# A change to a kernel

A Trainium2 kernel in Tile. Each change is traced through the code before it is run; then its result is given, and at the end why.

## The inputs

From the reference program:

~~~python
D_MODEL = 1024
BATCH = 1
SEQ = 1024
DEPTH = 1
CHUNK = 64
Q_BLOCK = 128
GMLP_BLOCK = 128
A_GROUPS = 4
A_GDIM = 64
A_WIDTH = A_GROUPS * A_GDIM
B_HEADS = 4
B_QK_DIM = 64
B_V_DIM = 2 * B_QK_DIM
B_WIDTH = B_HEADS * B_V_DIM
C_HEADS = 4
C_HEAD_DIM = 64
C_WIDTH = C_HEADS * C_HEAD_DIM
IDX_HEADS = 8
IDX_DIM = 32
TOPK_MAX = 256
MIX_WIDTH = A_WIDTH + B_WIDTH + C_WIDTH
FFN_HIDDEN = -(-8 * D_MODEL // (3 * 256)) * 256
OFF_A_U = 0
OFF_A_V = OFF_A_U + A_WIDTH
OFF_B_Q = OFF_A_V + A_WIDTH
OFF_B_K = OFF_B_Q + B_HEADS * 2 * B_QK_DIM
OFF_B_V = OFF_B_K + B_HEADS * 2 * B_QK_DIM
OFF_C_Q = OFF_B_V + B_WIDTH
OFF_C_K = OFF_C_Q + C_WIDTH
OFF_C_V = OFF_C_K + C_WIDTH
OFF_I_Q = OFF_C_V + C_WIDTH
OFF_I_K = OFF_I_Q + IDX_HEADS * IDX_DIM
OFF_I_W = OFF_I_K + IDX_DIM
IN_WIDTH = OFF_I_W + IDX_HEADS
DEEPNORM_ALPHA = (2 * DEPTH) ** 0.25
DEEPNORM_BETA = (8 * DEPTH) ** -0.25
LN_EPS = 1e-5
MIX_WIDTH_2 = D_MODEL
SB_WIDTH = D_MODEL // 2
SB_HEADS = 8
N_MOD = 6
EPS = 1e-6
def setup_inputs(seed=0):
    out = dict(first_inputs(seed))
    for name, value in second_inputs(seed + 1).items():
        if name != "x":
            out[name + "_2"] = value
    return out
def setup_inputs(seed=0):
    import zlib
    import numpy as np
    out = dict(_drawn_inputs(seed))
    spreads = {}
    factors = {'gmlp_b_s': 3.491,
     'gmlp_ln_g': 7.781,
     'gmlp_ln_b': 33.21,
     'lam_q1': 161.04,
     'lam_k2': 161.362,
     'diff_subln_g': 3.305,
     'ln2_b': 2.735,
     'b_cond_2': 3.582,
     'lam_k1': 3.887}
    for name, (base, spread) in spreads.items():
        noise = np.random.default_rng([zlib.crc32(name.encode()), seed]).standard_normal(out[name].shape)
        drawn = base * np.exp(spread * noise) if base else spread * noise
        out[name] = jnp.asarray(drawn.astype(out[name].dtype))
    for name, factor in factors.items():
        out[name] = (out[name] * factor).astype(out[name].dtype)
    return out
~~~

## The kernel

This version passes the check below. Parts that the changes do not touch are left out, as marked.

~~~python
import math
from itertools import chain
from contextlib import ExitStack
import concourse.bass as bass
import concourse.tile as tile
from concourse import mybir
from concourse._compat import with_exitstack
F32 = mybir.dt.float32
F32R = mybir.dt.float32r
BF16 = mybir.dt.bfloat16
F16 = mybir.dt.float16
I32 = mybir.dt.int32
U32 = mybir.dt.uint32
AF = mybir.ActivationFunctionType
OP = mybir.AluOpType
AX = mybir.AxisListType
PSUM = bass.MemoryType.PSUM
DRAM = bass.MemoryType.DRAM
S = 1024
D = 1024
P = 128
NB = S // P
KT = D // P
# ... lines 24 to 27 left out
LAM_INIT = 0.8 - 0.6 * math.exp(-0.3 * 0)
LN_EPS = 1e-5
RMS_EPS = 1e-6
BIG = 1.0e30
FMAX = 3.0e38
@with_exitstack
def two_blocks(ctx: ExitStack, tc: tile.TileContext, a, dbg=None):
    nc = tc.nc
    V, A, T, G, DMA = nc.vector, nc.scalar, nc.tensor, nc.gpsimd, nc.sync
    dbg = dbg or {}
    cst = ctx.enter_context(tc.tile_pool(name="cst", bufs=1))
    strm = ctx.enter_context(tc.tile_pool(name="strm", bufs=1))
    sml = ctx.enter_context(tc.tile_pool(name="sml", bufs=4))
    ps = ctx.enter_context(tc.tile_pool(name="ps", bufs=2, space=PSUM))
    dr = ctx.enter_context(tc.tile_pool(name="dr", bufs=1, space=DRAM))
    def pool(name, side="left"):
# ... lines 44 to 49 stand in the diff
        t = cst.tile(shape, dtype, name=name)
        DMA.dma_start(t, a[name] if src is None else src)
        return t
    def ps_mm(n, name="pmm"):
        t = ps.tile([P, 512], F32, tag="mm", name=name)
        return t[:, :n]
    def ps_tr():
        return ps.tile([P, 4, P], F32, tag="tr", name="ptr")
    def ps_lg():
        return ps.tile([P, 2, 512], F32, tag="lg", name="plg")
    def soon():
        return tc.high_priority(offset=4000)
    def split(hi, lo, src, hi_eng="act", lo_eng="dve"):
        if hi_eng == "act":
            A.copy(hi, src)
        else:
            V.tensor_copy(hi, src)
        eng = V if lo_eng == "dve" else G
        eng.tensor_tensor(lo, src, hi.bitcast(F32), op=OP.subtract)
    def load_split(src, shape, hi_eng="act", lo_eng="dve", alloc=slot):
        r = slot("raw", shape, F32, "raw")
        DMA.dma_start(r, src)
        h = alloc("w", shape, F32R, "wh")
        l = alloc("w", shape, F32R, "wl")
        with soon():
            split(h, l, r, hi_eng, lo_eng)
        return h, l
    def mm3(out, lh, ll, rh, rl, start, stop):
        T.matmul(out, lh, rh, start=start, stop=False)
        T.matmul(out, lh, rl, start=False, stop=False)
        T.matmul(out, ll, rh, start=False, stop=stop)
    def rsqrt(v, n):
        y = sml.tile([P, n], F32, tag=f"rs{n}", name="rs_y")
        t = sml.tile([P, n], F32, tag=f"rt{n}", name="rs_t")
        V.tensor_single_scalar(t.bitcast(I32), v.bitcast(I32), 1, op=OP.logical_shift_right)
        V.tensor_scalar(y.bitcast(I32), t.bitcast(I32), -1.0, 1597463007.0, op0=OP.mult, op1=OP.add)
        V.tensor_single_scalar(v, v, -0.5, op=OP.mult)
        for _ in range(3):
            if n == 1:
                V.scalar_tensor_tensor(t, y, v, y, op0=OP.mult, op1=OP.mult)
            else:
                V.tensor_tensor(t, y, y, op=OP.mult)
                V.tensor_tensor(t, t, v, op=OP.mult)
            V.scalar_tensor_tensor(y, t, 1.5, y, op0=OP.add, op1=OP.mult)
        return y
    def row(t, src):
        DMA.dma_start(t, src.partition_broadcast(P))
        return t
    p1, p1_done = pool("p1")
    xpool, x_done = pool("xpool", "right")
    xh, xl = [], []
    def load_x(k):
        r = slot("raw", [P, S], F32, "raw_x")
        DMA.dma_start(r, a["xT"][:, k, :])
        h = xpool.tile([P, S], F32R, name=f"xh{k}")
        l = xpool.tile([P, S], F32R, name=f"xl{k}")
        split(h, l, r)
        xh.append(h)
        xl.append(l)
    U0N = 296
    wu0 = []
    for i, (k0, nk) in enumerate(((0, 3), (3, 3), (6, 2))):
        h, l = load_split(a["wu0"][:, k0:k0 + nk, :], [P, nk, U0N], hi_eng="dve", lo_eng="pool")
        wu0.append((h, l, k0, nk))
        for k in range(k0, k0 + nk):
            load_x(k)
    ident = const("ident", [P, P])
    dist = p1.tile([P, S], F32, name="dist")
    DMA.dma_start(dist, a["dist"])
    qscale = p1.tile([P, 6], F32, name="qscale")
    DMA.dma_start(qscale, a["qscale"])
    def x_at(lo, k, t, n):
        return (xl if lo else xh)[k][:, t:t + n]
    def gemm_tm(wt, tb, n, at=x_at):
        o = ps_mm(n)
        for h, l, k0, nk in wt:
            for j in range(nk):
                k = k0 + j
                T.matmul(o, at(0, k, tb * P, P), h[:, j, :], start=(k == 0), stop=False)
                T.matmul(o, at(0, k, tb * P, P), l[:, j, :], start=False, stop=False)
                T.matmul(o, at(1, k, tb * P, P), h[:, j, :], start=False, stop=(k == KT - 1))
        return o
    def load_tm(src, lo_eng="pool"):
        out = []
        for k0 in (0, 4):
            h, l = load_split(src[:, k0:k0 + 4, :], [P, 4, 256], lo_eng=lo_eng)
            out.append((h, l, k0, 4))
        return out
    def gemm_fm(wt, th, at=x_at):
        h, l = wt
        o = ps_mm(512)
        for k in range(KT):
            mm3(o, h[:, k, :], l[:, k, :], at(0, k, th * 512, 512), at(1, k, th * 512, 512), k == 0, k == KT - 1)
        return o
    qk_d = [[dr.tile([P, S], F32, name=f"qkd{u}_{i}") for i in range(4)] for u in range(6)]
    bv_d = dr.tile([P, NB, 512], F32, name="bv_d")
    cv_d = dr.tile([P, NB, 256], F32, name="cv_d")
    mix_d = dr.tile([P, NB, D], F32, name="mix_d")
    GT = dict(tag="g", bufs=6)
    kp = p1.tile([P, S], F32R, name="kp", **GT)
    iw = p1.tile([P, NB, 8], F32, name="iw")
    def u0_out(tb, o):
        cv = xpool.tile([P, 256], F32, tag="cv", bufs=1, name="cv")
        A.copy(cv, o[:, 0:256])
        DMA.dma_start(cv_d[:, tb, :], cv)
        V.tensor_single_scalar(iw[:, tb, :], o[:, 256:264], 1.0 / 16.0, op=OP.mult)
        ka = xpool.tile([P, 4, 32], F32R, tag="ka", bufs=1, name="ka")
        kin = o[:, 264:296]
        kb = kin[:, None, :].to_broadcast([P, 2, 32])
        A.copy(ka[:, 0::2, :], kb)
        V.tensor_tensor(ka[:, 1::2, :], kb, ka[:, 0::2, :].bitcast(F32), op=OP.subtract)
        pt = ps_tr()
        T.transpose(pt[:, 0, :], ka.rearrange("p a b -> p (a b)").bitcast(F32), ident)
        A.copy(kp[:, tb * P:(tb + 1) * P], pt[:, 0, :])
    lgs = [ps_lg(), ps_lg()]
    first = [ps_mm(U0N), ps_mm(U0N)] + [lgs[i // 2][:, i % 2, :U0N] for i in range(4)]
    for h, l, k0, nk in wu0:
        for j in range(nk):
            k = k0 + j
            for tb, o in enumerate(first):
                tsl = slice(tb * P, (tb + 1) * P)
                T.matmul(o, xh[k][:, tsl], h[:, j, :], start=(k == 0), stop=False)
                T.matmul(o, xh[k][:, tsl], l[:, j, :], start=False, stop=False)
                T.matmul(o, xl[k][:, tsl], h[:, j, :], start=False, stop=(k == KT - 1))
    for tb, o in enumerate(first):
        u0_out(tb, o)
    for tb in range(len(first), NB):
        u0_out(tb, gemm_tm(wu0, tb, U0N))
    wiq = load_tm(a["wiq"], lo_eng="dve")
    xi_t = p1.tile([P, 4224], F32, name="xi")
    xi = {}
    off = 0
    for blk in range(2, NB):
        L = (blk + 1) * P
        xi[blk] = xi_t[:, off:off + L]
        off += L
    def key_chunks(L):
# ... lines 187 to 217 stand in the diff
    class TopkSet:
        def __init__(self, blks, on_act):
            self.blks, self.on_act, self.n = blks, on_act, len(blks)
            t = lambda nm, dt: p1.tile([P, self.n], dt, name=f"{nm}_{blks[0]}")
            self.cand, self.nxt, self.miss = t("cand", I32), t("nxt", I32), t("miss", I32)
            self.cnt, self.neg, self.lim = t("cnt", F32), t("neg", F32), t("lim", F32)
            self.junk = tie if on_act else junk_d
            if on_act:
                self.lo, self.hi, self.keep = t("lo", I32), t("hi", I32), t("keep", F32)
        def count_dve(self, i, thr, op):
            L = (self.blks[i] + 1) * P
            V.tensor_scalar(self.junk[:, :L], xi[self.blks[i]], thr, None, op0=op, op1=OP.add,
                            accum_out=self.cnt[:, i:i + 1])
        def init(self):
            for i in range(self.n):
                self.count_dve(i, 0.0, OP.is_ge)
                L = (self.blks[i] + 1) * P
                G.memset(self.lim[:, i:i + 1], float(2 * TOPK - L if self.on_act else TOPK))
            V.tensor_single_scalar(self.neg, self.cnt, float(TOPK), op=OP.is_lt)
            V.memset(self.cand, -(1 << 30) if self.on_act else 1 << 30)
            V.memset(self.nxt, (1 << 30) - 1 if self.on_act else -1 - (1 << 30))
            V.copy_predicated(self.cand, self.neg.bitcast(U32), self.nxt)
        def bit(self, bit):
            if bit:
                V.tensor_single_scalar(self.nxt, self.cand, 1 << (bit - 1), op=OP.bitwise_xor)
            else:
                V.tensor_copy(self.nxt, self.cand)
            for i in range(self.n):
                c = self.cand.bitcast(F32)[:, i:i + 1]
                if self.on_act:
                    L = (self.blks[i] + 1) * P
                    A.activation(junk_a[:, :L], xi[self.blks[i]], AF.Sign, bias=c, accum_out=self.cnt[:, i:i + 1])
                else:
                    self.count_dve(i, c, OP.is_ge)
            V.tensor_tensor(self.miss, self.cnt, self.lim, op=OP.is_lt)
            V.scalar_tensor_tensor(self.cand, self.miss, bit, self.nxt, op0=OP.logical_shift_left, op1=OP.bitwise_xor)
        def settle(self):
            if not self.on_act:
                return
            st, nxt, lo, hi, neg = self.cand, self.nxt, self.lo, self.hi, self.neg
            V.tensor_single_scalar(st, st, -2 ** 31, op=OP.bitwise_xor)
            V.tensor_scalar(neg, neg, -2.0, 1.0, op0=OP.mult, op1=OP.add)
            V.tensor_single_scalar(lo, st, 0xFFFF, op=OP.bitwise_and)
            V.tensor_single_scalar(hi, st, -65536, op=OP.bitwise_and)
            V.tensor_tensor(nxt, lo, neg, op=OP.add)
            V.tensor_single_scalar(lo, nxt, 0xFFFF, op=OP.bitwise_and)
            V.tensor_tensor(nxt, nxt, lo, op=OP.subtract)
            V.tensor_tensor(hi, hi, nxt, op=OP.add)
            V.tensor_tensor(hi, hi, lo, op=OP.bitwise_or)
            for i in range(self.n):
                self.count_dve(i, hi.bitcast(F32)[:, i:i + 1], OP.is_ge)
            V.tensor_single_scalar(self.keep, self.cnt, float(TOPK), op=OP.is_ge)
            V.copy_predicated(st, self.keep.bitcast(U32), hi)
        def mask(self):
            thr, cnt = self.cand.bitcast(F32), self.cnt
            for i, blk in enumerate(self.blks):
                L = (blk + 1) * P
                x = xi[blk]
                gt, eq = junk_d[:, :L], tie[:, :L]
                V.tensor_scalar(gt, x, thr[:, i:i + 1], None, op0=OP.is_gt, op1=OP.add, accum_out=cnt[:, i:i + 1])
                V.tensor_scalar(cnt[:, i:i + 1], cnt[:, i:i + 1], -1.0, float(TOPK), op0=OP.mult, op1=OP.add)
                V.tensor_single_scalar(x, x, thr[:, i:i + 1], op=OP.is_equal)
                V.tensor_tensor_scan(eq, x, x, 0.0, op0=OP.add, op1=OP.bypass)
# ... lines 281 to 335 stand in the diff
            t = pl.tile([P, S], F32R, tag="qk", bufs=bufs, name=f"qk{n}")
            DMA.dma_start(t.bitcast(F32)[0:64, :], src[i0][s * 64:(s + 1) * 64, :])
            DMA.dma_start(t.bitcast(F32)[64:128, :], src[i1][s * 64:(s + 1) * 64, :])
            out.append(t)
        return out
    def logits(qk, i, mask=None):
        q2h, q2l, k2 = qk
        L = (i + 1) * P
        nch, n = key_chunks(L)
        pl = ps_lg()
        isl = slice(i * P, L)
        for j, q in enumerate((q2h, q2l)):
            for c in range(nch):
                last = j == 1 and not (mask and c == nch - 1)
                T.matmul(pl[:, c, :n], q[:, isl], k2[:, c * n:(c + 1) * n], start=(j == 0), stop=last)
        if mask:
            e = L - (nch - 1) * n
            T.matmul(pl[:, nch - 1, e - P:e], mask[0], mask[1], start=False, stop=True)
        return pl[:, :nch, :L // nch], nch
    def expo(qk, i, bias, slope):
        L = (i + 1) * P
        pl, nch = logits(qk, i)
        e = p1.tile([P, S], F32, name="e", **GT)
        mn = sml.tile([P, 1], F32, tag="mn", name="mn", bufs=8)
        l = sml.tile([P, 1], F32, tag="l", name="l", bufs=8)
        V.tensor_tensor_reduce(chunked(e[:, :L], nch), pl, chunked(bias[:, :L], nch), -slope, FMAX, OP.add, OP.min, mn)
        A.activation(e[:, :L], e[:, :L], AF.Exp, scale=-1.0, bias=mn, accum_out=l)
        return e, l
    evn = [0]
    def probs_v(e, i, vt, nd, act_of, po=None):
        pt = e.rearrange("p (b t) -> p b t", t=P)
        for q in range(0, i + 1, 4):
            n = min(4, i + 1 - q)
            tr = ps_tr()
            for j in range(n):
                T.transpose(tr[:, j, :], pt[:, q + j, :], ident)
            evn[0] += 1
            if evn[0] % act_of[1] < act_of[0]:
                A.copy(pt[:, q:q + n, :], tr[:, :n, :])
            else:
                V.tensor_copy(pt[:, q:q + n, :], tr[:, :n, :])
        po = ps_tr()[:, 0, :nd] if po is None else po(nd)
# ... lines 378 to 428 stand in the diff
        DMA.dma_start(wsT, a["wsT"])
        G.memset(wsT[64:128, :, 0:64], 0.0)
        bs = const("bs", [P, 4])
        lng, lnb = gc[:, 512:768], gc[:, 768:1024]
        row(lng, a["gmlp_ln_g"])
        row(lnb, a["gmlp_ln_b"])
        vn_d = dr.tile([P, NB, 256], F32, name="vn_d")
        for q in range(4):
            vg = xpool.tile([P, 2, 256], F32, tag="stg", bufs=4, name="vg")
            for t in range(2):
                o = gemm_tm(wv, q * 2 + t, 256)
                with soon():
                    A.activation(vg[:, t, :], o, AF.Gelu_apprx_tanh)
            v3 = vg.rearrange("p t (g c) -> p (t g) c", c=64)
            mu = sml.tile([P, 8], F32, tag="mu", name="mu")
            V.reduce_sum(mu, v3, axis=AX.X)
            V.tensor_single_scalar(mu, mu, 1.0 / 64.0, op=OP.mult)
            V.tensor_tensor(v3, v3, mu[:, :, None].to_broadcast([P, 8, 64]), op=OP.subtract)
            sq = xpool.tile([P, 8, 64], F32, tag="stg", bufs=4, name="sqv")
            A.activation(sq, v3, AF.Square)
            va = sml.tile([P, 8], F32, tag="va", name="va")
            V.reduce_sum(va, sq, axis=AX.X)
            V.tensor_scalar(va, va, 1.0 / 64.0, LN_EPS, op0=OP.mult, op1=OP.add)
            rs = rsqrt(va, 8)
            V.tensor_tensor(v3, v3, rs[:, :, None].to_broadcast([P, 8, 64]), op=OP.mult)
# ... lines 454 to 459 stand in the diff
            DMA.dma_start(vg, vn_d[:, q * 2:q * 2 + 2, :])
            ug = xpool.tile([P, 2, 256], F32, tag="stg", bufs=4, name="ug")
            for t in range(2):
                o = gemm_tm(wu, q * 2 + t, 256)
                with soon():
                    A.activation(ug[:, t, :], o, AF.Gelu_apprx_tanh)
            for g in range(4):
                o = ps_mm(P)
                T.matmul(o, wsT[:, g, :], vg[:, :, g * 64:(g + 1) * 64], start=True, stop=True)
                ugg = ug[:, :, g * 64:(g + 1) * 64]
# ... lines 470 to 494 stand in the diff
    def acc_tile(name):
        return accp.tile([P, D], F32, tag="acc", bufs=8, name=name)
    class Act:
        def __init__(self, pl, name):
            self.pl, self.name, self.t = pl, name, {}
        def half(self, th):
            if th not in self.t:
                self.t[th] = [self.pl.tile([P, KT, 512], F32R, tag="act", bufs=4, name=f"{self.name}{th}{p}")
                              for p in "hl"]
            return self.t[th]
        def __call__(self, lo, k, t, n):
            return self.t[t // 512][lo][:, k, t % 512:t % 512 + n]
        def put(self, x, tb):
            hi, lo = self.half(tb // 4)
            ts = slice(tb % 4 * P, (tb % 4 + 1) * P)
            for q in (0, 4):
                tr = ps_tr()
                for j in range(4):
                    T.transpose(tr[:, j, :], x[:, (q + j) * P:(q + j + 1) * P], ident)
                A.copy(hi[:, q:q + 4, ts], tr)
                V.tensor_tensor(lo[:, q:q + 4, ts], tr, hi[:, q:q + 4, ts].bitcast(F32), op=OP.subtract)
    def wout_all(pl, src):
        out = []
        for k in range(KT):
            r = slot("raw", [P, D], F32, "raw")
            DMA.dma_start(r, src[k])
            h = pl.tile([P, D], F32R, name=f"woh{k}")
            l = pl.tile([P, D], F32R, name=f"wol{k}")
            split(h, l, r, lo_eng="pool" if k % 2 else "dve")
            out.append((h, l))
        return out
    def norm_stats(x):
        st = sml.tile([P, 2, 6], F32, tag="bst", name="bst")
        for c in range(2):
            V.bn_stats(st[:, c, :], x[:, c * 512:(c + 1) * 512])
        mv = sml.tile([P, 2], F32, tag="mv", name="mv")
        V.bn_aggr(mv, st)
        va = sml.tile([P, 1], F32, tag="va1", name="va1")
        V.tensor_scalar_add(va, mv[:, 1:2], LN_EPS)
        return mv[:, 0:1], rsqrt(va, 1)
    def layer_norm(x, g, b, eng2):
        mu, rs = norm_stats(x)
        sh = sml.tile([P, 1], F32, tag="shift", name="shift")
        V.scalar_tensor_tensor(sh, mu, -1.0, rs, op0=OP.mult, op1=OP.mult)
        A.activation(x, x, AF.Identity, bias=sh, scale=rs)
        G.tensor_tensor(x, x, g, op=OP.mult)
        eng2.tensor_tensor(x, x, b, op=OP.add)
    junk = cst.tile([P, D], BF16, name="junk")
    def rms_scale(x):
        ss = sml.tile([P, 1], F32, tag="ss", name="ss")
        A.activation(junk, x, AF.Square, accum_out=ss)
        V.tensor_scalar(ss, ss, 1.0 / D, RMS_EPS, op0=OP.mult, op1=OP.add)
        return rsqrt(ss, 1)
    def out_proj(wo, mix_t, into, norm, put, ahead):
        mt = {0: mix_t(0)}
        for tb in range(NB + ahead):
            if tb + 1 < NB:
# ... lines 552 to 554 left out
            if tb >= NB:
                continue
            mh, ml = mt.pop(tb)
            for dh in range(2):
                dsl = slice(dh * 512, (dh + 1) * 512)
                o = ps_mm(512)
                for k in range(KT):
                    wh, wl = wo[k]
                    T.matmul(o, mh[:, k, :], wh[:, dsl], start=(k == 0), stop=False)
                    T.matmul(o, mh[:, k, :], wl[:, dsl], start=False, stop=False)
                    T.matmul(o, ml[:, k, :], wh[:, dsl], start=False, stop=(k == KT - 1))
                into(tb, dsl, o)
            norm(tb)
    def transposed(tb, nk, mh, ml):
        m = slot("raw", [P, nk * P], F32, "mixrow")
        DMA.dma_start(m, mix_d[:, tb, 0:nk * P])
        for q in range(0, nk, 4):
            tr = ps_tr()
            for j in range(4):
                T.transpose(tr[:, j, :], m[:, (q + j) * P:(q + j + 1) * P], ident)
            A.copy(mh[:, q:q + 4, :], tr)
            V.tensor_tensor(ml[:, q:q + 4, :], tr, mh[:, q:q + 4, :].bitcast(F32), op=OP.subtract)
    wop, wo_done = pool("wop")
    wo = wout_all(wop, a["w_out"])
    g1 = row(slot("w", [P, D], F32, "ln1g"), a["ln1_g"])
    b1 = row(slot("w", [P, D], F32, "ln1b"), a["ln1_b"])
    x1 = Act(actp, "x1")
    acc = [acc_tile(f"acc{i}") for i in range(NB)]
    for tb in range(NB):
        DMA.dma_start(acc[tb], a["x"][tb * P:(tb + 1) * P, :])
    def mix1(tb):
        mh = slot("w", [P, KT, P], F32R, "mixh")
        ml = slot("w", [P, KT, P], F32R, "mixl")
        transposed(tb, 8, mh, ml)
        return mh, ml
    def res1(tb, dsl, o):
        V.scalar_tensor_tensor(acc[tb][:, dsl], acc[tb][:, dsl], ALPHA, o, op0=OP.mult, op1=OP.add)
    out_proj(wo, mix1, res1, lambda tb: layer_norm(acc[tb], g1, b1, V), lambda tb: x1.put(acc[tb], tb), 2)
    wo_done.close()
    x2_d = dr.tile([S, D], F32, name="x2_d")
    x3_d = dr.tile([S, D], F32, name="x3_d")
    mod_d = dr.tile([6, D], F32, name="mod_d")
    def ffn(pl, act, wg, wu, wd, first, into, after, extra=None, nlast=3, between=None):
        def gate_up(ft, th, g, u, hh, hl, c):
            pg = ps_lg()
            for n, (wh, wl) in enumerate((g, u)):
                for k in range(KT):
                    mm3(pg[:, n, :], wh[:, k, :], wl[:, k, :], act(0, k, th * 512, 512), act(1, k, th * 512, 512),
                        k == 0, k == KT - 1)
            s = pl.tile([P, 512], F32, tag="s", bufs=2, name="silu")
            with soon():
                A.activation(s, pg[:, 0, :], AF.Silu)
# ... lines 607 to 617 left out
        def down(hs, ws, tbs, off, put, done=None):
# ... lines 619 to 633 left out
        hs, ws = [], []
        nmain = NFT - nlast
        for ft in range(nmain):
# ... lines 637 to 645 left out
            if len(hs) == 2 or ft == nmain - 1:
                down(hs, ws, range(NB), 0, first if ft < 2 else into)
                hs, ws = [], []
        if between is not None:
            ws, last = [], None
            for th in range(2):
                hs = []
# ... lines 653 to 665 left out
        else:
            hs, ws = [], []
# ... lines 668 to 715 left out
        for tb in range(th * 4, th * 4 + 4):
            x2.put(acc[tb], tb)
    def after1(tb):
        if tb == 0:
            for nm, src in (("g2", a["ln2_g"]), ("b2", a["ln2_b"]), ("gm", mod_d[1]), ("sm", mod_d[0])):
                tail[nm] = row(fpool.tile([P, D], F32, tag="rows", bufs=4, name=nm), src)
# ... lines 722 to 740 left out
    G.affine_select(out=sbm[1], in_=sbm[1], pattern=[[-1, P]], compare_op=OP.is_gt, fill=-BIG, base=0,
                    channel_multiplier=1)
    QK2, LAG, PACE = 9, 4, 0.8
    def qk2_w(u, isk, early=False):
        return load_split(a["wqk2"][2 * u + isk], [P, KT, P], alloc=early_slot if early else slot)
    def early_slot(tag, shape, dtype, name):
        return p2.tile(shape, dtype, tag="qk", bufs=QK2, name=name) if tag == "w" else slot(tag, shape, dtype, name)
    def qk2_th(u, isk, wt, th):
        sf = 1.0 if isk else 0.125
        c = slice(th * 512, (th + 1) * 512)
        sh = p2.tile([P, 512], F32R, tag="stg", bufs=4, name="stgh2")
        sl = p2.tile([P, 512], F32R, tag="stg", bufs=4, name="stgl2")
# ... lines 753 to 758 left out
    def qk2_pieces(u):
        for isk in range(2):
            wt = qk2_w(u, isk)
# ... lines 762 to 764 left out
    def v2_w(half, early=False):
# ... lines 766 to 772 left out
        for tb in tbs:
            o = gemm_tm(wt, tb, 256, x2)
            t = p2.tile([P, 256], F32, tag="stg", bufs=4, name="v2")
# ... lines 776 to 778 left out
    def v2_pieces(half):
        wt = v2_w(half)
        for tb in range(0, NB, 2):
# ... lines 782 to 785 left out
    def pool_pieces(g):
        win = 2 << g
        PW = dict(tag="pw", bufs=3)
        wt = load_split(a["wu2"][g], [P, KT, P])
        u = p2.tile([P, S], F32, name="pu", **PW)
        for th in range(2):
# ... lines 792 to 796 left out
        sh = 1
# ... lines 798 to 810 left out
        for th in range(2):
            c = slice(th * 512, (th + 1) * 512)
            ph = p2.tile([P, 512], F32R, tag="stg", bufs=4, name="ph")
            pl = p2.tile([P, 512], F32R, tag="stg", bufs=4, name="pl")
# ... lines 815 to 817 left out
            mh = p2.tile([P, 512], F32R, tag="stg", bufs=4, name="mh")
            ml = p2.tile([P, 512], F32R, tag="stg", bufs=4, name="ml")
# ... lines 820 to 832 left out
    class Lane:
        def __init__(self, s):
            self.s, self.n, self.m, self.sb = s, 0, 0, {}
            self.qk = {0: load_qk(p2, QK2, qk2_d[0], s)}
        def weights(self):
            if self.n == 4 * NB:
                return
            u, i = divmod(self.n, NB)
            L = (i + 1) * P
            pl, nch = logits(self.qk[u], i, sbm)
            sa = acc_tile("sa")
            sb = acc_tile("sb")
            A.activation(chunked(sa[:, :L], nch), pl, AF.Sigmoid, scale=-1.0)
            A.activation(chunked(sb[:, :L], nch), pl, AF.Sigmoid)
            V.tensor_tensor_scan(sa[:, :L][:, ::-1], sa[:, :L][:, ::-1], sa[:, :L][:, ::-1], 1.0,
                                 op0=OP.mult, op1=OP.bypass)
            V.tensor_tensor(sb[:, :L - 1], sb[:, :L - 1], sa[:, 1:L], op=OP.mult)
            self.sb[self.n] = sb
            if i == NB - 1 and u < 3:
                self.qk[u + 1] = load_qk(p2, QK2, qk2_d[u + 1], self.s)
            self.n += 1
        def mix(self):
            u, i = divmod(self.m, NB)
            hs = slice(self.s * 64, (self.s + 1) * 64)
            vt = unit_tile(("v", u), lambda: load_v2(u))
            po = probs_v(self.sb.pop(self.m), i, vt[:, :, hs], 64, (1, 2), ps_mm)
            ot = unit_tile(("o", u, i // 4), lambda: p2.tile([P, 4, P], F32, tag="o", bufs=2, name="o2"))
            V.tensor_copy(ot[:, i % 4, hs], po)
            if self.s == 1:
                DMA.dma_start(mix_d[:, i, u * P:(u + 1) * P], ot[:, i % 4, :])
            self.m += 1
    early = [(u, isk, qk2_w(u, isk, u == 1)) for u in range(2) for isk in range(2)]
    wv0 = v2_w(0, True)
    for th in range(2):
        if th == 1:
            put_half(1)
        for u, isk, wt in early:
            qk2_th(u, isk, wt, th)
        v2_tbs(0, wv0, range(th * 4, th * 4 + 4))
    work = chain(qk2_pieces(2), v2_pieces(1), qk2_pieces(3), *(pool_pieces(g) for g in range(4)))
    lanes = [Lane(0), Lane(1)]
    credit, wo2 = 0.0, None
    lanes[0].weights()
    for n in range(4 * NB + LAG):
        live = [ln for s, ln in enumerate(lanes) if s * LAG <= n < 4 * NB + s * LAG]
# ... lines 878 to 905 left out
        if tb not in mx:
            mx[tb] = acc_tile("mix")
# ... lines 908 to 913 left out
        V.scalar_tensor_tensor(x, x, r, gpm, op0=OP.mult, op1=OP.mult)
        V.tensor_tensor(x, x, x2r[tb], op=OP.add)
        DMA.dma_start(x3_d[tb * P:(tb + 1) * P, :], x)
        r = rms_scale(x)
        V.scalar_tensor_tensor(x, x, r, gf, op0=OP.mult, op1=OP.mult)
        G.tensor_tensor(x, x, sf, op=OP.add)
# ... lines 920 to 924 left out
        if tb not in acc2:
# ... lines 926 to 944 left out
def layout(inp):
# ... lines 946 to 959 left out
    qk = []
# ... lines 961 to 1020 left out
~~~

## The check

Each version is built for the chip and then run in the instruction-level simulator with its race detector on. The run must end, and the outputs must be finite and agree with the reference within bounds. A version can fail by a data race, a semaphore race, a deadlock, NaN or inf, wrong values, a read of memory that it has not written, or a refusal by the build. The simulator fills memory that was never written with NaN and refuses most reads of bytes that still belong to an earlier tile. Tile gives a tile its slot at its first write; tiles of one tag take their slots in the order in which the code first writes them, while other ready work may be reordered; a deadlock over slots is found when the kernel is built. The race detector takes semaphore waits and drains, with what follows from them, as order. Queue order serves between TensorE's matmuls and transposes, except in the row-tile case below; on another engine it does not order a compute instruction's write after an earlier compute instruction's read, whatever the distance. It also counts as data races, when nothing orders them, two engines on one PSUM bank and 32-partition quadrant, reads included; two matmuls from different row tiles of one tiling mode into one bank and quadrant; and two Pool instructions in which different Q7 cores both read or both write the same 16 partitions, the cores being counted from each operand's start partition. A wait on an engine's compute instruction covers its earlier compute instructions. Most reads of SBUF or PSUM bytes last written under another tensor's name are refused, padding included.

## Change 1, to the kernel above

~~~diff
--- before.py
+++ after.py
@@ -44,6 +44,7 @@
         st = ExitStack()
         return st.enter_context(tc.tile_pool(name=name, bufs=1, side=side, reuse_waits="tile")), st
     SLOTS = {"raw": 3, "w": 6}
+    TPACE, FPACE, QKC = 1.1, 0.8, 9
     def slot(tag, shape, dtype, name):
         return strm.tile(shape, dtype, tag=tag, bufs=SLOTS[tag], name=name)
     def const(name, shape, dtype=F32, src=None):
@@ -187,31 +188,6 @@
         return (1, max(L, 256)) if L <= 512 else (2, L // 2)
     def chunked(t, nch):
         return t.rearrange("p (c n) -> p c n", c=nch)
-    for blk in (7, 5, 4, 6, 3, 2):
-        L = (blk + 1) * P
-        nch, n = key_chunks(L)
-        o = gemm_tm(wiq, blk, 256)
-        qa = p1.tile([P, 8, 4, 32], F32R, name="qa", **GT)
-        qb = o.rearrange("p (h d) -> p h d", d=32)[:, :, None, :].to_broadcast([P, 8, 2, 32])
-        A.copy(qa[:, :, 0:2, :], qb)
-        V.tensor_tensor(qa[:, :, 2:4, :], qb, qa[:, :, 0:2, :].bitcast(F32), op=OP.subtract)
-        qp = p1.tile([P, 8, P], F32R, name="qp", **GT)
-        for q in range(2):
-            pt = ps_tr()
-            for j in range(4):
-                T.transpose(pt[:, j, :], qa[:, q * 4 + j].rearrange("p a b -> p (a b)").bitcast(F32), ident)
-            A.copy(qp[:, q * 4:q * 4 + 4, :], pt)
-        for h in range(8):
-            pl = ps_lg()
-            for c in range(nch):
-                T.matmul(pl[:, c, :n], qp[:, h, :], kp[:, c * n:(c + 1) * n], start=True, stop=True)
-            r = p1.tile([P, S], F32, name="r", **GT)
-            A.activation(chunked(r[:, :L], nch), pl[:, :nch, :n], AF.Relu)
-            if h == 0:
-                V.tensor_scalar_mul(xi[blk], r[:, :L], iw[:, blk, 0:1])
-            else:
-                V.scalar_tensor_tensor(xi[blk], r[:, :L], iw[:, blk, h:h + 1], xi[blk], op0=OP.mult, op1=OP.add)
-        G.memset(xi[blk][0:64, L - 64:L], -FMAX)
     junk_a = p1.tile([P, S], BF16, name="junk_a")
     junk_d = p1.tile([P, S], F16, name="junk_d")
     tie = p1.tile([P, S], F16, name="tie")
@@ -281,55 +257,6 @@
                 V.scalar_tensor_tensor(eq, eq, cnt[:, i:i + 1], x, op0=OP.is_le, op1=OP.mult)
                 V.scalar_tensor_tensor(gt, gt, -1.0, eq, op0=OP.add, op1=OP.add)
                 V.scalar_tensor_tensor(x, gt, BIG, dist[:, (NB - 1 - blk) * P:][:, :L], op0=OP.mult, op1=OP.add)
-    sets = [TopkSet((7, 2), True), TopkSet((5, 4), True), TopkSet((6, 3), False)]
-    for t in sets:
-        t.init()
-    for bit in range(30, -1, -1):
-        for t in sets:
-            t.bit(bit)
-    for t in sets:
-        t.settle()
-    for t in sets:
-        t.mask()
-    subg = p1.tile([P, P], F32, name="subg")
-    row(subg, a["diff_subln_g"])
-    V.tensor_single_scalar(subg, subg, 1.0 - LAM_INIT, op=OP.mult)
-    lv = xpool.tile([P, 2, 2, 64], F32, tag="cv", bufs=1, name="lv")
-    for j, nm in enumerate(("lam_q1", "lam_q2", "lam_k1", "lam_k2")):
-        row(lv[:, j // 2, j % 2, :], a[nm])
-    V.tensor_tensor(lv[:, 0], lv[:, 0], lv[:, 1], op=OP.mult)
-    ls = sml.tile([P, 2], F32, tag="ls", bufs=1, name="ls")
-    V.reduce_sum(ls, lv[:, 0], axis=AX.X)
-    A.activation(ls, ls, AF.Exp)
-    neglam = p1.tile([P, 1], F32, name="neglam")
-    V.tensor_tensor(neglam, ls[:, 1:2], ls[:, 0:1], op=OP.subtract)
-    V.tensor_scalar_add(neglam, neglam, -LAM_INIT)
-    def bv_unit(half):
-        wt = load_tm(a["wbv"][half])
-        for tb in range(NB):
-            o = gemm_tm(wt, tb, 256)
-            t = xpool.tile([P, 256], F32, tag="cv", bufs=1, name="bv")
-            with soon():
-                V.tensor_copy(t, o)
-            DMA.dma_start(bv_d[:, tb, half * 256:(half + 1) * 256], t)
-    def qk_unit(u):
-        for isk in range(2):
-            wt = load_split(a["wqk"][2 * u + isk], [P, KT, P], lo_eng="pool")
-            for th in range(2):
-                c = slice(th * 512, (th + 1) * 512)
-                sh = xpool.tile([P, 512], F32R, tag="stg", bufs=4, name="stgh")
-                sl = xpool.tile([P, 512], F32R, tag="stg", bufs=4, name="stgl")
-                o = gemm_fm(wt, th)
-                with soon():
-                    if isk:
-                        A.copy(sh, o)
-                        V.tensor_tensor(sl, o, sh.bitcast(F32), op=OP.subtract)
-                    else:
-                        A.activation(sh, o, AF.Copy, scale=qscale[:, u:u + 1])
-                        V.scalar_tensor_tensor(sl, o, qscale[:, u:u + 1], sh.bitcast(F32),
-                                               op0=OP.mult, op1=OP.subtract)
-                DMA.dma_start(qk_d[u][2 * isk][:, c], sh.bitcast(F32))
-                DMA.dma_start(qk_d[u][2 * isk + 1][:, c], sl.bitcast(F32))
     def load_qk(pl, bufs, src, s):
         out = []
         for n, (i0, i1) in enumerate(((0, 0), (1, 1), (2, 3))):
@@ -378,51 +305,36 @@
         for b in range(i + 1):
             T.matmul(po, pt[:, b, :], vt[:, b, :], start=(b == 0), stop=(b == i))
         return po
-    def attn_b(h):
-        slope = 4.0 ** -(h + 1)
-        qk0 = load_qk(p1, 6, qk_d[h], 0)
-        qk1 = load_qk(p1, 6, qk_d[h], 1)
-        vt = p1.tile([P, NB, P], F32, tag="v", bufs=1, name="vB")
-        DMA.dma_start(vt, bv_d[:, :, h * P:(h + 1) * P])
-        ot = p1.tile([P, NB, P], F32, tag="o", bufs=2, name="oB")
-        for i in range(NB):
-            L = (i + 1) * P
-            bias = dist[:, (NB - 1 - i) * P:]
-            e0, l0 = expo(qk0, i, bias, slope)
-            e1, l1 = expo(qk1, i, bias, slope)
-            r0 = sml.tile([P, 1], F32, tag="r0", name="r0", bufs=8)
-            cc = sml.tile([P, 1], F32, tag="cc", name="cc", bufs=8)
-            V.reciprocal(cc, l1)
-            V.reciprocal(r0, l0)
-            V.scalar_tensor_tensor(cc, cc, l0, neglam, op0=OP.mult, op1=OP.mult)
-            V.scalar_tensor_tensor(e0[:, :L], e1[:, :L], cc, e0[:, :L], op0=OP.mult, op1=OP.add)
-            po = probs_v(e0, i, vt, P, (1, 2))
-            V.tensor_scalar_mul(ot[:, i, :], po, r0)
-        sq = p1.tile([P, NB, P], F32, tag="o", bufs=2, name="sqB")
-        G.tensor_tensor(sq, ot, ot, op=OP.mult)
-        va = sml.tile([P, NB], F32, tag="vb", name="vb")
-        V.reduce_sum(va, sq, axis=AX.X)
-        V.tensor_scalar(va, va, 1.0 / P, LN_EPS, op0=OP.mult, op1=OP.add)
-        rs = rsqrt(va, NB)
-        V.tensor_tensor(ot, ot, rs[:, :, None].to_broadcast([P, NB, P]), op=OP.mult)
-        G.tensor_tensor(ot, ot, subg[:, None, :].to_broadcast([P, NB, P]), op=OP.mult)
-        DMA.dma_start(mix_d[:, :, 256 + h * P:256 + (h + 1) * P], ot)
-    def attn_c(j, qpool):
-        vt = p1.tile([P, NB, P], F32, tag="v", bufs=1, name="vC")
-        DMA.dma_start(vt, cv_d[:, :, j * P:(j + 1) * P])
-        ot = p1.tile([P, NB, P], F32, tag="o", bufs=2, name="oC")
-        qks = [load_qk(qpool, 6, qk_d[4 + j], s) for s in range(2)]
-        for i in range(NB):
-            for s in range(2):
-                slope = 4.0 ** -(2 * j + s + 1)
-                bias = xi[i] if i >= 2 else dist[:, (NB - 1 - i) * P:]
-                e, l = expo(qks[s], i, bias, slope)
-                r0 = sml.tile([P, 1], F32, tag="r0", name="r0", bufs=8)
-                V.reciprocal(r0, l)
-                po = probs_v(e, i, vt[:, :, s * 64:(s + 1) * 64], 64, (2, 3))
-                V.tensor_scalar_mul(ot[:, i, s * 64:(s + 1) * 64], po, r0)
-            DMA.dma_start(mix_d[:, i, 768 + j * P:768 + (j + 1) * P], ot[:, i, :])
-    def gmlp():
+    def bv_pieces(half):
+        wt = load_tm(a["wbv"][half])
+        for tb in range(NB):
+            o = gemm_tm(wt, tb, 256)
+            t = xpool.tile([P, 256], F32, tag="cv", bufs=1, name="bv")
+            with soon():
+                V.tensor_copy(t, o)
+            DMA.dma_start(bv_d[:, tb, half * 256:(half + 1) * 256], t)
+            if tb % 2:
+                yield
+    def qk_pieces(u):
+        for isk in range(2):
+            wt = load_split(a["wqk"][2 * u + isk], [P, KT, P], lo_eng="pool")
+            for th in range(2):
+                c = slice(th * 512, (th + 1) * 512)
+                sh = xpool.tile([P, 512], F32R, tag="stg", bufs=4, name="stgh")
+                sl = xpool.tile([P, 512], F32R, tag="stg", bufs=4, name="stgl")
+                o = gemm_fm(wt, th)
+                with soon():
+                    if isk:
+                        A.copy(sh, o)
+                        V.tensor_tensor(sl, o, sh.bitcast(F32), op=OP.subtract)
+                    else:
+                        A.activation(sh, o, AF.Copy, scale=qscale[:, u:u + 1])
+                        V.scalar_tensor_tensor(sl, o, qscale[:, u:u + 1], sh.bitcast(F32),
+                                               op0=OP.mult, op1=OP.subtract)
+                DMA.dma_start(qk_d[u][2 * isk][:, c], sh.bitcast(F32))
+                DMA.dma_start(qk_d[u][2 * isk + 1][:, c], sl.bitcast(F32))
+                yield
+    def gmlp_pieces():
         wv = load_tm(a["wav"])
         gc = p1.tile([P, 1024], F32, tag="o", bufs=2, name="gc")
         wsT = gc[:, 0:512].rearrange("p (g t) -> p g t", g=4)
@@ -454,6 +366,7 @@
             G.tensor_tensor(vg, vg, lng[:, None, :].to_broadcast([P, 2, 256]), op=OP.mult)
             G.tensor_tensor(vg, vg, lnb[:, None, :].to_broadcast([P, 2, 256]), op=OP.add)
             DMA.dma_start(vn_d[:, q * 2:q * 2 + 2, :], vg)
+            yield
         wu = load_tm(a["wau"])
         for q in range(4):
             vg = xpool.tile([P, 2, 256], F32, tag="stg", bufs=4, name="vg2")
@@ -470,25 +383,175 @@
                 V.scalar_tensor_tensor(ugg, o.rearrange("p (t c) -> p t c", c=64), bs[:, g:g + 1], ugg,
                                        op0=OP.add, op1=OP.mult)
             DMA.dma_start(mix_d[:, q * 2:q * 2 + 2, 0:256], ug)
-    gmlp()
-    for half in range(2):
-        bv_unit(half)
-    qk_unit(0)
-    qk_unit(1)
-    attn_b(0)
-    qk_unit(2)
-    attn_b(1)
-    qk_unit(3)
-    attn_b(2)
-    qk_unit(4)
-    qk_unit(5)
-    attn_b(3)
+            yield
+    work = chain(gmlp_pieces(), bv_pieces(0), qk_pieces(0))
+    for blk in (7, 5, 4, 6, 3, 2):
+        L = (blk + 1) * P
+        nch, n = key_chunks(L)
+        o = gemm_tm(wiq, blk, 256)
+        qa = p1.tile([P, 8, 4, 32], F32R, name="qa", **GT)
+        qb = o.rearrange("p (h d) -> p h d", d=32)[:, :, None, :].to_broadcast([P, 8, 2, 32])
+        A.copy(qa[:, :, 0:2, :], qb)
+        V.tensor_tensor(qa[:, :, 2:4, :], qb, qa[:, :, 0:2, :].bitcast(F32), op=OP.subtract)
+        qp = p1.tile([P, 8, P], F32R, name="qp", **GT)
+        for q in range(2):
+            pt = ps_tr()
+            for j in range(4):
+                T.transpose(pt[:, j, :], qa[:, q * 4 + j].rearrange("p a b -> p (a b)").bitcast(F32), ident)
+            A.copy(qp[:, q * 4:q * 4 + 4, :], pt)
+        for h in range(8):
+            pl = ps_lg()
+            for c in range(nch):
+                T.matmul(pl[:, c, :n], qp[:, h, :], kp[:, c * n:(c + 1) * n], start=True, stop=True)
+            r = p1.tile([P, S], F32, name="r", **GT)
+            A.activation(chunked(r[:, :L], nch), pl[:, :nch, :n], AF.Relu)
+            if h == 0:
+                V.tensor_scalar_mul(xi[blk], r[:, :L], iw[:, blk, 0:1])
+            else:
+                V.scalar_tensor_tensor(xi[blk], r[:, :L], iw[:, blk, h:h + 1], xi[blk], op0=OP.mult, op1=OP.add)
+            if h in (3, 7):
+                next(work, None)
+        G.memset(xi[blk][0:64, L - 64:L], -FMAX)
+    def topk():
+        sets = [TopkSet((7, 2), True), TopkSet((5, 4), True), TopkSet((6, 3), False)]
+        for t in sets:
+            t.init()
+        yield
+        for bit in range(30, -1, -1):
+            for t in sets:
+                t.bit(bit)
+            yield
+        for t in sets:
+            t.settle()
+        yield
+        for t in sets:
+            t.mask()
+            yield
+    class Paced:
+        def __init__(self, gen, pace):
+            self.gen, self.pace, self.credit = gen, pace, 0.0
+        def __call__(self):
+            self.credit += self.pace
+            while self.credit >= 1:
+                self.credit -= 1
+                if next(self.gen, True):
+                    return True
+    select = Paced(topk(), TPACE)
+    for _ in work:
+        select()
+    subg = p1.tile([P, P], F32, name="subg")
+    row(subg, a["diff_subln_g"])
+    V.tensor_single_scalar(subg, subg, 1.0 - LAM_INIT, op=OP.mult)
+    lv = xpool.tile([P, 2, 2, 64], F32, tag="cv", bufs=1, name="lv")
+    for j, nm in enumerate(("lam_q1", "lam_q2", "lam_k1", "lam_k2")):
+        row(lv[:, j // 2, j % 2, :], a[nm])
+    V.tensor_tensor(lv[:, 0], lv[:, 0], lv[:, 1], op=OP.mult)
+    ls = sml.tile([P, 2], F32, tag="ls", bufs=1, name="ls")
+    V.reduce_sum(ls, lv[:, 0], axis=AX.X)
+    A.activation(ls, ls, AF.Exp)
+    neglam = p1.tile([P, 1], F32, name="neglam")
+    V.tensor_tensor(neglam, ls[:, 1:2], ls[:, 0:1], op=OP.subtract)
+    V.tensor_scalar_add(neglam, neglam, -LAM_INIT)
+    class LaneB:
+        def __init__(self):
+            self.n = self.m = 0
+            self.e = {}
+        def weights(self):
+            if self.n == 4 * NB:
+                return
+            h, i = divmod(self.n, NB)
+            if i == 0:
+                self.qk = [load_qk(p1, 6, qk_d[h], m) for m in range(2)]
+            L = (i + 1) * P
+            bias = dist[:, (NB - 1 - i) * P:]
+            slope = 4.0 ** -(h + 1)
+            e0, l0 = expo(self.qk[0], i, bias, slope)
+            e1, l1 = expo(self.qk[1], i, bias, slope)
+            r0 = sml.tile([P, 1], F32, tag="r0", name="r0", bufs=8)
+            cc = sml.tile([P, 1], F32, tag="cc", name="cc", bufs=8)
+            V.reciprocal(cc, l1)
+            V.reciprocal(r0, l0)
+            V.scalar_tensor_tensor(cc, cc, l0, neglam, op0=OP.mult, op1=OP.mult)
+            V.scalar_tensor_tensor(e0[:, :L], e1[:, :L], cc, e0[:, :L], op0=OP.mult, op1=OP.add)
+            self.e[self.n] = e0, r0
+            self.n += 1
+        def mix(self):
+            h, i = divmod(self.m, NB)
+            if i == 0:
+                self.vt = p1.tile([P, NB, P], F32, tag="v", bufs=1, name="vB")
+                DMA.dma_start(self.vt, bv_d[:, :, h * P:(h + 1) * P])
+                self.ot = p1.tile([P, NB, P], F32, tag="o", bufs=2, name="oB")
+            e0, r0 = self.e.pop(self.m)
+            po = probs_v(e0, i, self.vt, P, (1, 2), ps_mm)
+            ot = self.ot
+            V.tensor_scalar_mul(ot[:, i, :], po, r0)
+            self.m += 1
+            if i < NB - 1:
+                return
+            sq = p1.tile([P, NB, P], F32, tag="o", bufs=2, name="sqB")
+            G.tensor_tensor(sq, ot, ot, op=OP.mult)
+            va = sml.tile([P, NB], F32, tag="vb", name="vb")
+            V.reduce_sum(va, sq, axis=AX.X)
+            V.tensor_scalar(va, va, 1.0 / P, LN_EPS, op0=OP.mult, op1=OP.add)
+            rs = rsqrt(va, NB)
+            V.tensor_tensor(ot, ot, rs[:, :, None].to_broadcast([P, NB, P]), op=OP.mult)
+            G.tensor_tensor(ot, ot, subg[:, None, :].to_broadcast([P, NB, P]), op=OP.mult)
+            DMA.dma_start(mix_d[:, :, 256 + h * P:256 + (h + 1) * P], ot)
+    class LaneC:
+        def __init__(self, qpool):
+            self.qpool = qpool
+            self.n = self.m = 0
+            self.e = {}
+            self.qk = {0: self.load(0)}
+        def load(self, j):
+            return [load_qk(self.qpool, QKC, qk_d[4 + j], s) for s in range(2)]
+        def weights(self):
+            if self.n == 2 * NB:
+                return
+            j, i = divmod(self.n, NB)
+            bias = xi[i] if i >= 2 else dist[:, (NB - 1 - i) * P:]
+            self.e[self.n] = []
+            for s in range(2):
+                e, l = expo(self.qk[j][s], i, bias, 4.0 ** -(2 * j + s + 1))
+                r0 = sml.tile([P, 1], F32, tag="r0", name="r0", bufs=8)
+                V.reciprocal(r0, l)
+                self.e[self.n].append((e, r0))
+            if i == NB - 1 and j == 0:
+                self.qk[1] = self.load(1)
+            self.n += 1
+        def mix(self):
+            j, i = divmod(self.m, NB)
+            if i == 0:
+                self.vt = p1.tile([P, NB, P], F32, tag="v", bufs=1, name="vC")
+                DMA.dma_start(self.vt, cv_d[:, :, j * P:(j + 1) * P])
+                self.ot = p1.tile([P, NB, P], F32, tag="o", bufs=2, name="oC")
+            ot = self.ot
+            for s, (e, r0) in enumerate(self.e.pop(self.m)):
+                hs = slice(s * 64, (s + 1) * 64)
+                po = probs_v(e, i, self.vt[:, :, hs], 64, (2, 3), ps_mm)
+                V.tensor_scalar_mul(ot[:, i, hs], po, r0)
+            DMA.dma_start(mix_d[:, i, 768 + j * P:768 + (j + 1) * P], ot[:, i, :])
+            self.m += 1
+    fill = Paced(chain(qk_pieces(1), bv_pieces(1), *(qk_pieces(u) for u in range(2, 6))), FPACE)
+    lane = LaneB()
+    lane.weights()
+    for n in range(4 * NB):
+        lane.weights()
+        fill()
+        select()
+        lane.mix()
+    for g in (fill.gen, select.gen):
+        for _ in g:
+            pass
     x_done.close()
     accp, _ = pool("accp", "right")
     ctx.push(_)
     qpool, q_done = pool("qpool", "right")
-    attn_c(0, qpool)
-    attn_c(1, qpool)
+    lane = LaneC(qpool)
+    lane.weights()
+    for n in range(2 * NB):
+        lane.weights()
+        lane.mix()
     q_done.close()
     p1_done.close()
     actp, act_done = pool("actp")
~~~

### Trace

1. The diff, hunk by hunk.
 - Constants: `TPACE, FPACE, QKC = 1.1, 0.8, 9`. `SLOTS = {"raw": 3, "w": 6}` is unchanged context.
 - The indexer loop over `blk` moves below `gmlp_pieces`. It gains `if h in (3, 7): next(work, None)`. It touches tag "g" (6), PSUM tags "mm", "tr", "lg", and the `wiq` tiles in tag "w".
 - The top-k driver becomes the generator `topk()`; `subg`, `lv`, `neglam` move.
 - `bv_unit`, `qk_unit`, `gmlp` become generators with yields. They touch "w", "raw", "mm", "stg", "cv", and DRAM tiles `bv_d`, `qk_d`, `vn_d`, `mix_d`.
 - `attn_b`, `attn_c` become `LaneB`, `LaneC`, with weights one index ahead of mix and `po` taken from `ps_mm`.
 - `qpool` tag "qk" grows from 6 to 9 tiles.

2. Paced fill against DRAM reads. Question: does `load_qk(p1, 6, qk_d[h], m)` ever get emitted before `qk_pieces(h)` has written `qk_d[h]`? `qk_pieces(0)` is in `work`, drained by `for _ in work: select()`. The fill order is qk1 (4 pieces), bv1 (4), qk2 (4), qk3, qk4, qk5. Index 8 is emitted in trip n=7, after 7 fill calls: credit 5.6, so 5 pieces, and 4 are needed. Index 16 comes in trip 15, after 15 calls: nominally 12.0, and exactly 12 are needed.
 Rounding decides that one. The credit goes 0.8, then 1.6 leaving 0.6000000000000001, then 1.4000000000000001 leaving 0.4000000000000001, then 1.2000000000000002, then 1.0000000000000002. The error is upward, so 5 calls give 4 pieces with a small positive remainder; 10 give 8 and 15 give 12. Each `next` ends at the `yield` after both DMAs, so the twelfth includes the last store to `qk_d[2]`. Index 24 comes after 23 calls with 18 pieces; 16 are needed. The reads follow the writes.

3. `bv_d`. Heads 0 and 1 need half 0, which is in `work`. Head 2 starts mixing in trip 16, after 17 fill calls (13 pieces); `bv_pieces(1)` ends at piece 8. `qk_d[4]`, `qk_d[5]` and the masked `xi` are complete because `for g in (fill.gen, select.gen)` drains both before `LaneC`. This closes.

4. Tag "g" in the lanes. `LaneB` holds e0(n), e0(n+1) and briefly e1(n+1): 3 of 6. `LaneC` holds two indices times two streams: 4 of 6. `r0` has 8 buffers. Tag "qk" in p1 has 6 tiles and a new head's six follow every logits call of the old head. In qpool, six of 9 are held, and the second load comes after the last j=0 logits. None of these blocks.

5. New operands: `po(nd)` returns `ps_mm(P)` or `ps_mm(64)`, a PSUM slice of one bank, written by TensorE and read by VectorE. That is legal by the access table of the Trainium skill's PSUM page.

6. Now the indexer loop with work inside it. First trip, blk=7: `wiq` was made by `load_tm(a["wiq"], lo_eng="dve")`. `load_tm` runs `for k0 in (0, 4)` and each pass calls `load_split`, whose `alloc("w", ...)` makes `h` and `l`. So `wiq` is 4 tiles of tag "w". All four are read by `gemm_tm(wiq, blk, 256)` in every trip, the last at blk=2. They are therefore not released before that gemm. Tag "w" has 6 slots, leaving 2 once the earlier `wu0` tiles are finished.

7. At blk=7, h=3, `next(work, None)` enters `gmlp_pieces`. Its first line is `wv = load_tm(a["wav"])`: four more "w" tiles. The k0=0 pair can take the two remaining slots. The k0=4 pair must wait for slots, and the `wiq` tiles and the k0=0 pair hold them. 4 + 4 = 8 against 6. In the earlier code `gmlp()` came after the whole `blk` loop, so every `wiq` reader preceded `wv` and the slots simply came back.

8. Question: can the scheduler escape by running the remaining `wiq` gemms first? Other ready work may be reordered, so `gemm_tm(wiq, 5, 256)` would have to run before the `wv` gemms finish. It writes `o = ps_mm(n)`, a tile of tag "mm" in `ps`, where `bufs=2`. Tiles of one tag are first written in code order. After blk 7's `o`, which `qa`'s two instructions read and free, that order is:
 - `o` of `gemm_tm(wv, 0, 256)` (q=0, t=0);
 - `o` of `gemm_tm(wv, 1, 256)` (q=0, t=1);
 - `o` of `gemm_tm(wiq, 5, 256)`.
 The yield comes only after both t gemms, so both stand ahead of blk 5.

9. Following the slots: with the k0=0 pair resident, t=0 can issue its k=0..3 matmuls and take one "mm" slot; t=1 likewise takes the other. Neither can issue k=4..7, since `h` and `l` of the second pair are unwritten. Each `o` is released only after `A.activation(vg[:, t, :], o, AF.Gelu_apprx_tanh)`, which needs the `stop=(k == KT - 1)` matmul. So no "mm" slot frees. The third "mm" tile, blk 5's, has no slot. If the `wv` gemms do not start at all, blk 5's `o` still may not be written ahead of them. Either branch blocks.

10. The cycle, link by link: `wv`'s second `h` waits for a "w" slot; all candidates belong to `wiq` or to `wv`'s first pair; `wiq` waits for its readers at blk 5, 4, 6, 3 and 2; blk 5's gemm waits for an "mm" slot behind the two `wv` outputs; those outputs wait for `wv`'s second `h`. `wv`'s first pair cannot free either, because the q=1..3 gemms read it too. `soon()` raises priority only and creates no slot.

11. Could other storage serve? `slot` takes `bufs=SLOTS[tag]` from `strm`, and `load_tm` passes no `alloc`, so the second pair has nowhere else to go. Tag "raw" does not matter: the split that would drain it is what waits. The left-out lines are outside these calls.

12. Remaining places, briefly. Tag "o" (2): `gc` is released when `gmlp_pieces` ends, inside the blk loop's 12 pieces (gmlp is 8), before `LaneB`. Tag "cv" (1): `lv` is read by `reduce_sum` before `bv_pieces(1)` writes it. `topk()` yields 36 times and is drained before `LaneC`. The three extra qpool tiles add 12 KiB after `x_done.close()`; the total cannot be formed from the printed lines.

13. Weighing: the DRAM pacing holds, with an exact 12 of 12 as its tightest point. The fault is the slot cycle between tags "w" and "mm" at the first `next(work, None)`. It rests on fixed counts (8 tiles for 6 slots, 3 outputs for 2) and on code order, so no schedule avoids it, and the build should find it before any value is computed. The forecast is a deadlock.

Verdict before the run: it deadlocks (chance of passing: 5 in 100).

### Result

The version deadlocked.

~~~text
DeadlockException: Deadlock detected!
Tile wh_543 (needed by I-545, InstTensorCopy from kernel.py::65) is waiting for a slot of tag 'w' of pool 'strm' (bufs=6); all of that tag's slots are held by wh_456, wh_462, wh_537, wl_457, wl_463, wl_538.
Tile raw_1515 (needed by I-1516, InstDMACopy from kernel.py::72) is waiting for a slot of tag 'raw' (without tag= or offset=, a tile's tag is its name) of pool 'strm' (bufs=3); all of that tag's slots are held by raw_1055, raw_1061, raw_541.
Tile pmm_660 (needed by I-661, InstMatmult from kernel.py::129) is waiting for a slot of tag 'mm' of pool 'ps' (bufs=2); all of that tag's slots are held by pmm_556, pmm_582.
If the tiles on a line above must be live at the same time, raise bufs= for their tag or give some of them another tag.
  line 1080, in kernel: with _tile.TileContext(nc) as tc:
~~~

## Trying a fix

Steps 6 to 10 found it: wh_543 is `wv`'s; wh_456, wl_457, wh_462 and wl_463 are `wiq`'s. By count pmm_660 is the `wv` output entered at h=7, still ahead of blk 5's. `wiq` needs storage outside "w"; p1's six "qk" slots idle until `LaneB`.

~~~diff
--- before.py
+++ after.py
@@ -131,8 +131,8 @@
                 T.matmul(o, at(1, k, tb * P, P), h[:, j, :], start=False, stop=(k == KT - 1))
         return o
-    def load_tm(src, lo_eng="pool"):
+    def load_tm(src, lo_eng="pool", alloc=slot):
         out = []
         for k0 in (0, 4):
-            h, l = load_split(src[:, k0:k0 + 4, :], [P, 4, 256], lo_eng=lo_eng)
+            h, l = load_split(src[:, k0:k0 + 4, :], [P, 4, 256], lo_eng=lo_eng, alloc=alloc)
             out.append((h, l, k0, 4))
         return out
@@ -177,5 +177,7 @@
     for tb in range(len(first), NB):
         u0_out(tb, gemm_tm(wu0, tb, U0N))
-    wiq = load_tm(a["wiq"], lo_eng="dve")
+    def wiq_slot(tag, shape, dtype, name):
+        return p1.tile(shape, dtype, tag="qk", bufs=6, name=name)
+    wiq = load_tm(a["wiq"], lo_eng="dve", alloc=wiq_slot)
     xi_t = p1.tile([P, 4224], F32, name="xi")
     xi = {}
~~~

The four `wiq` tiles take four of six p1 "qk" slots at the same 4 KiB, so no space is added. Their last reader, blk 2, precedes `LaneB`'s first load. Tag "w" then holds at most four tiles per piece of work. The 9-tile qpool plus `accp` need 68 KiB where `xpool` held over 72. The risk left is a hidden fault in the interleaved lanes or in left-out lines, which the first deadlock kept from running. Chance of passing: 85 in 100.

The patched version passed the check.

The run confirms that the build finds no deadlock and that the check passes; the patched version was not run on a chip. The patch cures the fault: `wiq` no longer shares slots with `work`, and no overlap is given up. Until blk 2's gemm, four of p1's six "qk" slots are taken. Raising `"w": 6` to 8 is another place to mend only if SBUF is freed for it first, untested here. It costs 8 KiB per partition if no tile of tag "w" in the left-out lines is larger than 4 KiB.

## Why change 1 failed

The deciding rules are that tiles of one tag are first written in code order, which the check states, and that the slot counts in the code are fixed. Before the change `gmlp()` followed the whole blk loop, so every `wiq` read preceded the `wv` loads. The build refuses the failing version, so no program from it reaches a chip.

The trace in hindsight. Steps 7 and 8 decided it: `wiq` still live when `wv` asks for four tiles, and the "mm" order closing the escape. Step 8 has one false entry: its list puts "`o` of `gemm_tm(wiq, 5, 256)`" third. The second `next(work, None)`, at h=7 of blk 7, runs q=1 of `gmlp_pieces` first, so `gemm_tm(wv, 2, 256)` and `gemm_tm(wv, 3, 256)` also precede blk 5. Step 9 repeats it in "The third "mm" tile, blk 5's", as do step 10 in "behind the two `wv` outputs" and step 13 in "3 outputs for 2"; four outputs precede blk 5's. The cycle stands. The pacing of steps 2 and 3 recounts correctly, and the patched version, which leaves it alone, passed. The cycle itself needs no left-out line.

To carry over. When a generator's pieces are interleaved into a loop, list the tiles of a shared tag that the loop still has to read and add those that the generator must hold at the same time. If the sum exceeds `bufs`, check whether the remaining readers must wait for the generator, through the slots of another tag, as here, or in any other way.
